# A change to a kernel

A Trainium2 kernel in raw Bass. Each change is traced through the code before it is run; then its result is given, and at the end why.

## The inputs

From the reference program:

~~~python
D_MODEL = 1024
BATCH = 1
SEQ = 512
DEPTH = 1
GRID_W = 64
CTX_LEN = 256
D_MIX = D_MODEL
D_REC = D_MIX // 2
D_ATT = D_MIX - D_REC
HEAD_DIM = 64
N_ATT_HEADS = D_ATT // HEAD_DIM
N_REC_BLOCKS = 8
REC_BLOCK = D_REC // N_REC_BLOCKS
CONV_W = 4
CONV_PAD_LEFT = 2
LRU_C = 8.0
WIN_ROWS = 8
WIN_COLS = 16
D_FF = 2816
N_MOD = 9
RES_W_FFN = 0.5
EPS = 1e-6
NEG_INF = -1e30
C_RG = D_REC
C_Q = 2 * D_REC
C_K = C_Q + D_ATT
C_V = C_K + D_ATT
D_IN = C_V + D_ATT
kernel_name = "hybrid_rglru_natten_macaron_dit_layer"
_drawn_inputs = setup_inputs
def setup_inputs(seed: int = 0) -> dict:
    key = jax.random.key(seed)
    ks = jax.random.split(key, 24)
    nrm = jax.random.normal
    f32 = jnp.float32
    lam_u = jax.random.uniform(ks[20], (DEPTH, 2, D_REC), f32, 0.9, 0.999)
    a0 = lam_u ** (1.0 / LRU_C)
    return {
        "x": nrm(ks[0], (BATCH, SEQ, D_MODEL), f32),
        "c": nrm(ks[1], (BATCH, D_MODEL), f32),
        "ctx": nrm(ks[2], (BATCH, CTX_LEN, D_MODEL), f32),
        "c_ctx": nrm(ks[3], (D_MODEL,), f32),
        "w_mod": nrm(ks[4], (DEPTH, D_MODEL, N_MOD * D_MODEL), f32) * D_MODEL ** -0.5,
        "b_mod": nrm(ks[5], (DEPTH, N_MOD * D_MODEL), f32) * 0.02,
        "norm_pre": 1.0 + 0.05 * nrm(ks[6], (DEPTH, 3, D_MODEL), f32),
        "norm_post": 1.0 + 0.05 * nrm(ks[7], (DEPTH, 3, D_MODEL), f32),
        "ffn1_w_gu": nrm(ks[8], (DEPTH, D_MODEL, 2 * D_FF), f32) * D_MODEL ** -0.5,
        "ffn1_w_down": nrm(ks[9], (DEPTH, D_FF, D_MODEL), f32) * D_FF ** -0.5,
        "ffn2_w_gu": nrm(ks[10], (DEPTH, D_MODEL, 2 * D_FF), f32) * D_MODEL ** -0.5,
        "ffn2_w_down": nrm(ks[11], (DEPTH, D_FF, D_MODEL), f32) * D_FF ** -0.5,
        "w_in": nrm(ks[12], (DEPTH, D_MODEL, D_IN), f32) * D_MODEL ** -0.5,
        "w_out": nrm(ks[13], (DEPTH, D_MIX, D_MODEL), f32) * D_MIX ** -0.5,
        "conv_w": nrm(ks[14], (DEPTH, CONV_W, D_REC), f32) * CONV_W ** -0.5,
        "conv_b": nrm(ks[15], (DEPTH, D_REC), f32) * 0.02,
        "lru_wa": nrm(ks[16], (DEPTH, 2, N_REC_BLOCKS, REC_BLOCK, REC_BLOCK), f32) * REC_BLOCK ** -0.5,
        "lru_ba": nrm(ks[17], (DEPTH, 2, D_REC), f32) * 0.02,
        "lru_wx": nrm(ks[18], (DEPTH, 2, N_REC_BLOCKS, REC_BLOCK, REC_BLOCK), f32) * REC_BLOCK ** -0.5,
        "lru_bx": nrm(ks[19], (DEPTH, 2, D_REC), f32) * 0.02,
        "lru_lambda": jnp.log(a0) - jnp.log1p(-a0),
        "na_rpb": nrm(ks[21], (DEPTH, N_ATT_HEADS, 2 * WIN_ROWS - 1, 2 * WIN_COLS - 1), f32) * 0.1,
    }
def setup_inputs(seed=0):
    import zlib
    import numpy as np
    out = dict(_drawn_inputs(seed))
    spreads = {}
    factors = {'conv_b': 3.67, 'lru_ba': 49.223, 'lru_bx': 8.0, 'na_rpb': 50.909}
    for name, (base, spread) in spreads.items():
        noise = np.random.default_rng([zlib.crc32(name.encode()), seed]).standard_normal(out[name].shape)
        drawn = base * np.exp(spread * noise) if base else spread * noise
        out[name] = __import__('jax').numpy.asarray(drawn.astype(out[name].dtype))
    for name, factor in factors.items():
        out[name] = (out[name] * factor).astype(out[name].dtype)
    return out
~~~

## The kernel

This version passes the check below. Parts that the changes do not touch are left out, as marked.

~~~python
from contextlib import ExitStack
import concourse.bass as bass
from concourse import mybir
F32 = mybir.dt.float32
F32R = mybir.dt.float32r
ALU = mybir.AluOpType
ACT = mybir.ActivationFunctionType
AX_X = mybir.AxisListType.X
P = 128
D = 1024
KC = D // P
HALF_D = D // 2
LAT, CTX = 512, 256
TOK = LAT + CTX
NLT, NCT = LAT // P, CTX // P
NTT = NLT + NCT
# ... lines 17 to 19 left out
REC = 512
RC = REC // P
GRID_W, ROWS = 64, 8
NH, DH = 8, 64
HPAIRS = NH // 2
QCOLS = 16
KCOLS = 32
NBLK = GRID_W // QCOLS
KSTART = [0, 8, 24, 32]
LOCK = ROWS * KCOLS
UNITS = 2 * NBLK
# ... lines 31 to 34 left out
SLOTS = 6
PADW = 776
# ... lines 37 to 46 left out
N_ALT, N_IN, N_OUT = 16, 20, 8
T_GATE = 2 * N_ALT
T_OUT = T_GATE + (N_IN - N_ALT)
N_MIX = T_OUT + N_OUT
# ... lines 51 to 64 left out
RAW = U_FFN1
def mix_use(n):
    return MIX[n % SLOTS], U_MIX[MIX[n % SLOTS]] + n // SLOTS
def step_tile(n):
    return 2 * n if n < N_ALT else T_GATE + n - N_ALT
def known(v):
    return isinstance(v, int)
def build(nc, x, c, ctx_in, c_ctx, w_mod, b_mod, norm_pre, norm_post, w_gu1, w_dn1, w_gu2, w_dn2,
# ... lines 73 to 81 left out
    rpb_full = nc.dram_tensor("rpb_full", (3, P, NH, LOCK), F32, kind="Internal").ap()
    with ExitStack() as ctx:
        base = 16512
        ctx.enter_context(nc.sbuf_tensor("fence", [P, (229344 - base) // 4], F32))
        def at(name, off, shape, dt=F32):
            return nc.alloc_sbuf_tensor_at(name, shape, dt, offset=base + off)
        YX_O = 0
        HH_O = YX_O + 4 * NTT * D
        HL_O = HH_O + 4 * KC * TOK
        W_O = HL_O + 4 * KC * TOK
        M_O = W_O + 3 * SLOTS * 4 * D
        S_O = M_O + 62656
        YX = at("YX", YX_O, [P, NTT, D])
        HH = at("HH", HH_O, [P, KC, TOK], F32R)
        HL = at("HL", HL_O, [P, KC, TOK], F32R)
        WR = at("WR", W_O, [P, SLOTS, D])
        WH = at("WH", W_O + SLOTS * 4 * D, [P, SLOTS, D], F32R)
        WL = at("WL", W_O + 2 * SLOTS * 4 * D, [P, SLOTS, D], F32R)
# ... lines 100 to 120 left out
        XR = at("XR", M_O, [P, RC, PADW])
        T = at("T", M_O + 12416, [P, 3, SCANW])
        Q = at("Q", M_O + 21696, [P, HPAIRS, LAT])
        K = at("K", M_O + 29888, [P, HPAIRS, TOK])
        V = at("V", M_O + 42176, [P, HPAIRS, TOK])
        GR = at("GR", M_O + 54464, [P, RC, LAT])
        XC = at("XC", M_O + 54464, [P, SCANW])
        T3 = at("T3", M_O + 54464 + 3104, [P, SCANW])
# ... lines 129 to 136 stand in the diff
        YR6 = at("YR6", M_O + 42176, [P, 6, LAT], F32R)
        YR7 = [at(f"YR7_{j}", HL_O + 4 * TOK * (6 + j), [P, LAT], F32R) for j in range(2)]
        YRH = [YR6[:, j, :] for j in range(4)]
        YRL = [YR6[:, 4, :], YR6[:, 5, :], YR7[0][:, :], YR7[1][:, :]]
        YAH = at("YAH", M_O, [P, HPAIRS, LAT], F32R)
        YAL = at("YAL", M_O + 54464, [P, HPAIRS, LAT], F32R)
# ... lines 143 to 155 stand in the diff
        def small(name, shape, dt=F32):
            t = at(name, so[0], shape, dt)
            n = 4
            for v in shape[1:]:
# ... lines 160 to 163 left out
        IDENT = small("IDENT", [P, P])
        MOD = small("MOD", [P, 72, 2])
# ... lines 166 to 169 left out
        APRE = small("APRE", [P, KC, 2])
# ... lines 171 to 177 left out
        NMX = small("NMX", [P, UNITS])
        DEN = small("DEN", [P, UNITS])
        RDEN = small("RDEN", [P, UNITS])
        PS = ctx.enter_context(nc.psum_tensor("PS", [P, 8, 512], F32))
        def sem(name):
            return ctx.enter_context(nc.semaphore(name))
        landed, hi_made, lo_made, used = ([sem(f"{n}{i}") for i in range(SLOTS)]
# ... lines 185 to 188 left out
        c_in, rows_in, rpb_zeroed, rpb_put, rpb_spread, bias_in, gw_in, stored = (sem(n) for n in (
            "c_in", "rows_in", "rpb_zeroed", "rpb_put", "rpb_spread", "bias_in", "gw_in", "stored"))
        zero_set, ident_set, mhalf_set, y_zeroed, gw_zeroed, pads_zeroed, ones_set = (sem(n) for n in (
            "zero_set", "ident_set", "mhalf_set", "y_zeroed", "gw_zeroed", "pads_zeroed", "ones_set"))
        c_turned, rows_turned, c1_made, c2_made, cs_made, c4_hi, c4_made, lam_abs, lam_exp, logc_made = (sem(n) for n in (
            "c_turned", "rows_turned", "c1_made", "c2_made", "cs_made", "c4_hi", "c4_made", "lam_abs", "lam_exp", "logc_made"))
        mrow_act, mrow_dve, mod01_turned, mod01_made, a_made, mod_own, mod_hi, mod_lo, mod_red, mod_made, mod78_made = (
            sem(n) for n in ("mrow_act", "mrow_dve", "mod01_turned", "mod01_made", "a_made", "mod_own", "mod_hi",
                             "mod_lo", "mod_red", "mod_made", "mod78_made"))
        sq_pre, sq_post, rstd_pre, rstd_post, pool_own, dve_own = (sem(n) for n in (
            "sq_pre", "sq_post", "rstd_pre", "rstd_post", "pool_own", "dve_own"))
        dg_made, turned, h_hi, h_32, h_lo, h_lo_c = (sem(n) for n in (
            "dg_made", "turned", "h_hi", "h_32", "h_lo", "h_lo_c"))
        silu_made, au_made, a_hi, a_lo = ([sem(f"{n}{r}") for r in range(2)] for n in (
            "silu_made", "au_made", "a_hi", "a_lo"))
        y_ready, y_added, diag_made, grow_ps, grow_made, ysum, yg_pool, yg_dve, resid, onesr_set = (sem(n) for n in (
            "y_ready", "y_added", "diag_made", "grow_ps", "grow_made", "ysum", "yg_pool", "yg_dve", "resid",
# ... lines 206 to 215 stand in the diff
        PRE_C, POST_C = [0, 12, 22], [6, 18, 26]
        PRE_N, POST_N = [0, NTT, 2 * NTT], [0, NTT, NTT + NLT]
        def dg(n):
            return DG5 if n == 2 else DG
        def h32(n, k):
# ... lines 221 to 228 stand in the diff
        def added_before(n):
            return n * PAIRS * 2 * NTT
        def token_halves(ntok):
            w = 384 if ntok == TOK else 512
            return [(j, slice(w * j, w * j + w), w) for j in range(ntok // w)]
        block = ctx.enter_context(nc.Block())
        @block.sync
        def _(sp):
            def load(s, u, src):
                if not known(u) or u > RAW[s]:
                    sp.wait_ge(lo_made[s], u - RAW[s])
                elif u:
                    sp.wait_ge(used[s], u)
                dst = WR[:, s, :]
                if len(src.shape) == 3:
                    dst = dst.rearrange("p (k n) -> p k n", n=src.shape[2])
# ... lines 245 to 308 left out
            def spread_bias(i):
                sp.wait_ge(rpb_put, 16 * ROWS)
                for v, first in ((0, 31), (1, 23), (2, 15)):
                    for e in range(2):
                        src = rpb_rows[:, :, :, bass.ds(i * -2 + first - e, KCOLS)].rearrange("q h r x -> q (h r) x")
                        dst = rpb_full[v, bass.ds(i * 16 + 8 * e, 8)].rearrange("q h (r x) -> q (h r) x", x=KCOLS)
# ... lines 315 to 321 left out
            for t in range(NTT):
                if t >= 2:
                    sp.wait_ge(resid, t - 1)
                sp.dma_start(XST[:, t % 2, :], x_t[t] if t < NLT else ctx_t[t - NLT]).then_inc(xst_in[t % 2], 16)
# ... lines 326 to 328 left out
            sp.wait_ge(gw_zeroed, 1)
            for g, w in ((0, lru_wa), (1, lru_wx)):
                src = w.rearrange("l d (c two) i j -> (l two) i (d c) j", two=2)
                for h in range(2):
                    dst = GW[DH * h:DH * h + DH, g].rearrange("p d c n -> p (d c) n")[:, :, DH * h:DH * h + DH]
                    sp.dma_start(dst, src[h]).then_inc(gw_in, 16)
            for t in range(6, 29):
                mix_load(t)
            s, u = mix_use(step_tile(11))
            sp.wait_ge(used[s], u + 1)
# ... lines 339 to 350 stand in the diff
                sp.wait_ge(resid, POST_N[2] + t + 1)
                sp.dma_start(out_t[t], YX[:, t, :]).then_inc(stored, 16)
            sp.wait_ge(stored, 16 * NLT)
        @block.scalar
        def _(act):
            def make_hi(s, u):
# ... lines 357 to 359 left out
                nc.scalar.activation(WH[:, s, :], WR[:, s, :], ACT.Copy).then_inc(hi_made[s], 1)
            squares = []
            def square(src, junk, col, done):
# ... lines 363 to 365 left out
                nc.scalar.activation(junk, src, ACT.Square, scale=D ** -0.5, accum_out=SS[:, col:col + 1]).then_inc(done, 1)
            def h_full(n):
                for k in range(KC):
# ... lines 369 to 377 left out
                    ins = nc.scalar.activation(h32(n, k)[:, 0:LAT], PS[:, b, 0:LAT], ACT.Identity,
                                               bias=MOD[:, m, 0:1], scale=APRE[:, k, 0:1])
                    if PRE_T[n] == NTT:
                        ins = nc.scalar.activation(h32(n, k)[:, LAT:TOK], PS[:, b + 1, 0:CTX], ACT.Identity,
                                                   bias=MOD[:, m, 1:2], scale=APRE[:, k, 1:2])
# ... lines 383 to 491 left out
            def rec_unit(r):
# ... lines 493 to 496 left out
                nc.scalar.activation(T[:, 0, :].rearrange("p (h w) -> p h w", h=2), PS[:, 4:6, 0:HSW],
                                     ACT.Sigmoid, bias=C2[:, R_BA + j:R_BA + j + 1]).then_inc(r_sig, 1)
                nc.scalar.activation(T[:, 1, :].rearrange("p (h w) -> p h w", h=2), PS[:, 6:8, 0:HSW],
                                     ACT.Sigmoid, bias=C2[:, R_BX + j:R_BX + j + 1]).then_inc(x_sig, 1)
                act.wait_ge(r_sig, r + 1)
                nc.scalar.activation(T[:, 2, :], T[:, 0, :], ACT.Exp, scale=LOGC[:, j:j + 1])
                nc.scalar.activation(T3[:, :], T[:, 0, :], ACT.Tanh, scale=LOGC[:, j:j + 1]).then_inc(r_at, 1)
                act.wait_ge(om_made, r + 1)
                nc.scalar.activation(T[:, 0, :], T[:, 0, :], ACT.Sqrt, scale=-1.0).then_inc(root, 1)
# ... lines 506 to 512 stand in the diff
                    rec_unit(REC_STEP[n])
                if n >= N_ALT:
                    if n == N_ALT:
                        act.wait_ge(scanned, 2 * RC)
# ... lines 517 to 553 stand in the diff
                make_hi(s, U_FFN2[s])
            h_full(2)
# ... lines 556 to 559 left out
        def _(pool):
# ... lines 561 to 565 left out
            def make_lo(s, u):
                pool.wait_ge(hi_made[s], u - RAW[s] + 1)
                nc.gpsimd.tensor_tensor(WL[:, s, :], WR[:, s, :], WH[:, s, :].bitcast(F32),
                                        ALU.subtract).then_inc(lo_made[s], 1)
# ... lines 570 to 635 left out
            pool.wait_ge(scanned, 2 * RC)
            nc.gpsimd.memset(ONES5[:, :], 1.0).then_inc(ones_set, 1)
            after_own(nc.gpsimd.memset(MASK[:, :, :], 0.0))
            def window(v, x0, n, base_, step, cm):
                part = MASK[:, v, x0:x0 + n]
                after_own(nc.gpsimd.affine_select(out=part, in_=part, compare_op=ALU.is_ge, fill=NEG, base=base_,
                                                  pattern=[[step, n]], channel_multiplier=cm))
            window(0, 0, 16, 64 + 7, 8, -1)
            window(0, 16, 16, 56 - 128, -8, 1)
            window(1, 0, 32, 7, 8, -1)
# ... lines 646 to 662 stand in the diff
                make_lo(s, U_FFN2[s])
            pool.wait_ge(turned, 3 * KC)
# ... lines 665 to 669 left out
        def _(pe):
            def turn(n, chunks):
                last = PRE_T[n] - 1
                def part(k, tiles):
                    for t in tiles:
                        bank, col = (2 * (k % 4), t) if t < NLT else (2 * (k % 4) + 1, t - NLT)
                        pe.wait_ge(dg_made, PRE_N[n] + t + 1)
                        ins = nc.tensor.matmul(PS[:, bank, col * P:col * P + P], YX[:, t, k * P:k * P + P],
                                               dg(n)[:, t, :], start=True, stop=True)
# ... lines 679 to 685 stand in the diff
                    part(k, [last] if k in early else range(last + 1)).then_inc(turned, 1)
            def project(s, halves, banks, wait_k=None):
# ... lines 688 to 699 left out
            def three(out_ps, lh, ll, rh, rl, first, last):
                nc.tensor.matmul(out_ps, lh, rh, start=first, stop=False)
                nc.tensor.matmul(out_ps, lh, rl, start=False, stop=False)
                return nc.tensor.matmul(out_ps, ll, rh, start=False, stop=last)
            def ffn(n, uses, B, A, Dn):
# ... lines 705 to 737 left out
                with pe.Fori(0, PAIRS, 1) as i:
                    pe.wait_ge(au_made[1], i + cb + 1)
                    up(1, i + 1, 0)
                    for q in range(2):
# ... lines 742 to 748 stand in the diff
                                c0 = 4 * m + 2 * r
                                nc.tensor.matmul(PS[:, 7, c0:c0 + 2], MH[:, r, m * P:m * P + P], ONESR[:, :],
                                                 start=True, stop=False)
                                ins = nc.tensor.matmul(PS[:, 7, c0:c0 + 2], ML[:, r, m * P:m * P + P], ONESR[:, :],
                                                       start=False, stop=True)
                        ins.then_inc(mod_red, 1)
                    for j in range(nj):
                        if n == 0 and j == 3:
                            pe.wait_ge(mod_made, i + 1)
# ... lines 758 to 763 stand in the diff
                    pe.wait_ge(lo_made[Dn[q]], uses[Dn[q]] - RAW[Dn[q]] + PAIRS + 1)
                for r in range(2):
                    pe.wait_ge(a_lo[r], cb + PAIRS + 1)
                for j in range(nj):
                    if j >= 4 and j % 2 == 0:
                        pe.wait_ge(ysum, n * NTT + j // 2 - 1)
# ... lines 770 to 803 left out
            nc.tensor.transpose(PS[:, 3, 0:N_R2], R2[0:N_R2, :], IDENT[0:N_R2, 0:N_R2]).then_inc(rows_turned, 1)
            pe.wait_ge(mrow_act, 1)
            pe.wait_ge(mrow_dve, 1)
            for m in range(2 * KC):
                ins = nc.tensor.transpose(PS[:, 4, 2 * m:2 * m + 2], MROW[0:2, m * P:m * P + P], IDENT[0:2, 0:2])
            ins.then_inc(mod01_turned, 1)
            pe.wait_ge(c2_made, 1)
            turn(0, (1,))
            pe.wait_ge(mod01_made, 1)
# ... lines 813 to 819 stand in the diff
            both = [lat, (1, slice(LAT, TOK), CTX)]
            for n in range(N_IN):
                s, u = mix_use(step_tile(n))
                pe.wait_ge(lo_made[s], u - RAW[s] + 1)
                if 2 <= n < N_ALT + 2:
                    pe.wait_ge(proj_out, n - 1)
                elif n >= N_ALT + 2:
                    pe.wait_ge(gelu_out, n - N_ALT - 1)
# ... lines 828 to 830 left out
                if n < N_ALT:
                    s, u = mix_use(step_tile(n) + 1)
                    pe.wait_ge(lo_made[s], u - RAW[s] + 1)
# ... lines 834 to 855 left out
                    ins.then_inc(gates, 1)
            pe.wait_ge(gelu_out, N_IN - N_ALT)
# ... lines 858 to 864 stand in the diff
                        src = V[:, t, k0:k0 + P]
                    else:
                        src = V[:, t, LAT + (j - 8) * P:LAT + (j - 7) * P]
                    ins = nc.tensor.transpose(PS[:, j % 4, t * P:t * P + P], src, IDENT[:, :])
                ins.then_inc(vt, 1)
# ... lines 870 to 929 stand in the diff
                ins.then_inc(used[s], 1)
            for t in range(NLT):
                tk = slice(t * P, t * P + P)
                for half in range(2):
                    col = slice(half * HALF_D, half * HALF_D + HALF_D)
                    for k in range(4):
                        s, u = mix_use(T_OUT + 4 + k)
                        if t == 0 and half == 0:
                            pe.wait_ge(lo_made[s], u - RAW[s] + 1)
# ... lines 939 to 941 left out
            pe.wait_ge(wo_done, NLT)
            for k in range(4):
                pe.nop().then_inc(used[mix_use(T_OUT + 4 + k)[0]], 1)
# ... lines 945 to 947 left out
        def _(dve):
# ... lines 949 to 1018 left out
            def post(n):
                tiles = POST_T[n]
                yb = {0: PAIRS * 2 * NTT, 2: (PAIRS + 1) * 2 * NTT + PAIRS * 2 * NLT}.get(n)
                def rest(q):
                    dve.wait_ge(rstd_post, POST_N[n] + q + 1)
                    c0 = POST_C[n] + q
                    if n == 1:
                        yg = YX[:, NLT + q % 2, :]
                        dve.wait_ge(yg_dve, yg_b + q + 1)
                    else:
                        yg = YG[:, q % 2, :]
                        if q % 2 == 0:
                            dve.wait_ge(yg_pool, yg_pb + q // 2 + 1)
                        else:
                            dve.wait_ge(yg_dve, yg_b + q // 2 + 1)
                    x0 = YX[:, q, :]
                    if n == 0:
                        dve.wait_ge(xst_in[q % 2], 16 * (q // 2 + 1))
                        x0 = XST[:, q % 2, :]
                    nc.vector.scalar_tensor_tensor(out=YX[:, q, :], in0=yg, scalar=RS[:, c0:c0 + 1], in1=x0, op0=ALU.mult,
                                                   op1=ALU.add).then_inc(resid, 1)
                def next_diagonal(q):
                    dve.wait_ge(rstd_pre, PRE_N[n + 1] + q + 1)
                    c0 = PRE_C[n + 1] + q
                    nc.vector.tensor_scalar(dg(n + 1)[:, q, :], IDENT[:, :], RS[:, c0:c0 + 1], None,
                                            ALU.mult).then_inc(dg_made, 1)
                yg_b, yg_pb = (0, NTT // 2, NTT // 2 + NLT)[n], (0, 0, NTT // 2)[n]
                for t in range(tiles):
                    if n == 1:
                        if t == 0:
                            dve.wait_ge(grow_made, n + 1)
# ... lines 1050 to 1052 left out
                        nc.vector.tensor_tensor(YX[:, NLT + t % 2, :], PS[:, 2 * t:2 * t + 2, :].rearrange("p a n -> p (a n)"),
                                                GROW5[:, :], ALU.mult).then_inc(yg_dve, 1)
                        if t >= 1:
                            next_diagonal(t - 1)
                        rest(t)
                        continue
                    dve.wait_ge(y_ready, yb + 2 * t + 2)
                    b = 4 + 2 * (t % 2)
# ... lines 1061 to 1070 stand in the diff
                        else:
# ... lines 1072 to 1077 stand in the diff
                    rest(tiles - 1)
                if n < 2:
                    next_diagonal(tiles - 1)
            dve.wait_ge(ident_set, 1)
            for t in range(NTT):
                dve.wait_ge(rstd_pre, t + 1)
                nc.vector.tensor_scalar(DG[:, t, :], IDENT[:, :], RS[:, PRE_C[0] + t:PRE_C[0] + t + 1], None,
                                        ALU.mult).then_inc(dg_made, 1)
            dve.wait_ge(used[M01[-1]], U_FFN1[M01[-1]])
            nc.vector.tensor_copy(MROW[0:2, D:2 * D].rearrange("p (a n) -> p a n", a=2), PS[0:2, 6:8, :]).then_inc(mrow_dve, 1)
# ... lines 1088 to 1116 left out
            nc.vector.scalar_tensor_tensor(out=LOGC[:, :], in0=acc, scalar=-2.0 * LRU_C, in1=mn, op0=ALU.mult,
                                           op1=ALU.add).then_inc(logc_made, 1)
# ... lines 1119 to 1126 left out
            def project_out(n):
                s, u = mix_use(step_tile(n))
                dve.wait_ge(used[s], u + 1)
                g, t, b = n // 4, n % 4, 2 * (n % 2)
                if n == 0:
                    dve.wait_ge(pads_zeroed, 1)
# ... lines 1133 to 1144 stand in the diff
                dve.wait_ge(used[s], u + 1)
                m = M8[:, (n % 2) * KC:(n % 2) * KC + KC, :]
                p4 = PS[:, 7, 0:32].rearrange("p (m a h) -> p m a h", a=2, h=2)
                if n < 2:
                    bm = C1[:, R_BMOD + 56 + (n % 2) * KC:R_BMOD + 56 + (n % 2) * KC + KC].unsqueeze(2)
# ... lines 1150 to 1152 left out
                nc.vector.tensor_tensor(m, p4[:, :, :, 1], m, ALU.add).then_inc(mod78_made, 1)
                dve.wait_ge(mod78_made, n + 1)
            def conv(cc):
# ... lines 1156 to 1158 left out
                dve.wait_ge(proj_out, cc + 1)
# ... lines 1160 to 1167 left out
            def rec_unit(r):
# ... lines 1169 to 1180 left out
                def part(t, lo, n):
                    v = t[:, lo:lo + n]
                    return v if d == 0 else v[:, ::-1]
                last = CTX0 + (CTX - 1 if d == 0 else 0)
                after_own(nc.vector.tensor_tensor_scan(part(hs, CTX0, CTX), part(a, CTX0, CTX), part(u, CTX0, CTX), 0.0,
                                                       ALU.mult, ALU.add))
                if d == 0:
                    nc.vector.tensor_tensor_scan(y, a[:, 0:LAT], u[:, 0:LAT], hs[:, last:last + 1],
                                                 ALU.mult, ALU.add).then_inc(scanned, 1)
                else:
# ... lines 1191 to 1193 left out
                    nc.vector.tensor_tensor(y, y, hs[:, 0:LAT], ALU.add).then_inc(scanned, 1)
# ... lines 1195 to 1202 left out
                    if r % 2 == 1 and r < 7:
                        conv(r // 2 + 1)
# ... lines 1205 to 1251 stand in the diff
            diagonal(2, 1, DIAG2, 0.5)
            post(2)
# ... lines 1254 to 1271 left out
~~~

## The check

Each version is built for the chip and then run in the instruction-level simulator with its race detector on. The run must end, and the outputs must be finite and agree with the reference within bounds. A version can fail by a data race, a semaphore race, a deadlock, NaN or inf, wrong values, a read of memory that it has not written, or a refusal by the build. The simulator fills memory that was never written with NaN and refuses most reads of bytes that still belong to an earlier tile.

## Change 1, to the kernel above

~~~diff
--- before.py
+++ after.py
@@ -129,8 +129,14 @@
         GW = at("GW", YX_O + 4 * NLT * D, [P, 2, 2, RC, P])
         HHf = at("HHf", HH_O, [P, KC, TOK])
         HLf = at("HLf", HL_O, [P, KC, TOK])
-        VB = HHf[:, :, 0:LAT]
-        VC = HLf[:, 0:2, 0:LAT]
+        VCL = at("VCL", W_O + 2 * 4 * D, [P, 2, LAT], F32R)
+        def v_hi(j, cols):
+            return HH[:, j, cols] if j < 8 else HL[:, j - 8, cols]
+        def v_lo(j, off, n):
+            if j >= 8:
+                return VCL[:, j - 8, off:off + n] if known(off) else VCL[:, j - 8, bass.ds(off, n)]
+            w, s, o = (WH, WL)[j // 4], 4 + (j % 4) // 2, off + LAT * (j % 2)
+            return w[:, s, o:o + n] if known(off) else w[:, s, bass.ds(o, n)]
         BIAS3 = HHf[:, :, LAT:TOK]
         BIAS0 = HLf[:, :, LAT:TOK]
         BIASM = HLf[:, 2:6, 0:LAT]
@@ -143,13 +149,17 @@
         GROW5 = at("GROW5", M_O + 8192, [P, D])
         DIAG5 = at("DIAG5", M_O + 12416, [P, 1, KC, P])
         PR = at("PR", M_O + 12416, [P, 2, LOCK + CTX])
-        PT = at("PT", M_O + 16512, [P, 2, LOCK + CTX])
+        PTH = at("PTH", M_O + 16512, [P, 2, LOCK + CTX], F32R)
+        PTL = at("PTL", W_O + 3 * 4 * D, [P, 2, LOCK + CTX], F32R)
         JUNK5 = at("JUNK5", M_O + 16512, [P, D])
         ONES5 = at("ONES5", M_O + 20608, [P, P])
         MASK = at("MASK", M_O + 21120, [P, 3, KCOLS])
-        QS = at("QS", YX_O + 4 * NLT * D, [P, LAT])
-        KS = at("KS", YX_O + 4 * NLT * D + 2048, [P, TOK])
-        ON = at("ON", YX_O + 4 * NLT * D + 5120, [P, NBLK, P])
+        qk_at = [W_O + 4 * 4 * D, W_O]
+        QH = [at(f"QH{e}", qk_at[e], [P, LAT], F32R) for e in range(2)]
+        QL = [at(f"QL{e}", qk_at[e] + 2048, [P, LAT], F32R) for e in range(2)]
+        KH = [at(f"KH{e}", qk_at[e] + 4096, [P, TOK], F32R) for e in range(2)]
+        KL = [at(f"KL{e}", YX_O + 4 * NLT * D + 3072 * e, [P, TOK], F32R) for e in range(2)]
+        ON = at("ON", YX_O + 4 * NLT * D + 6144, [P, NBLK, P])
         DG5 = at("DG5", M_O + 34816, [P, NLT, P])
         H5 = at("H5", M_O + 38080, [P, 2, LAT])
         so = [S_O]
@@ -206,10 +216,10 @@
             "onesr_set"))
         proj_out, gelu_out, xc_made, gates, r_sig, x_sig, r_at, om_made, root, scanned = (sem(n) for n in (
             "proj_out", "gelu_out", "xc_made", "gates", "r_sig", "x_sig", "r_at", "om_made", "root", "scanned"))
-        vt, vt_act, vt_dve, mask_own, bias_made, yr_f, yr_hi, yr_lo = (sem(n) for n in (
-            "vt", "vt_act", "vt_dve", "mask_own", "bias_made", "yr_f", "yr_hi", "yr_lo"))
-        qs_made, ks_made, scores, biased, maxed, exps, pt_ps, pt_made, pv, inverted, on_made, ot, ya_hi, ya_lo = (
-            sem(n) for n in ("qs_made", "ks_made", "scores", "biased", "maxed", "exps", "pt_ps", "pt_made", "pv",
+        vt, vt_hi, vt_lo, biasm_in, bias_made, biasm_made, mask_set, yr_f, yr_hi, yr_lo = (sem(n) for n in (
+            "vt", "vt_hi", "vt_lo", "biasm_in", "bias_made", "biasm_made", "mask_set", "yr_f", "yr_hi", "yr_lo"))
+        qk_hi, qk_made, scores, biased, maxed, exps, pt_ps, pt_hi, pt_lo, pv, inverted, on_made, ot, ya_hi, ya_lo = (
+            sem(n) for n in ("qk_hi", "qk_made", "scores", "biased", "maxed", "exps", "pt_ps", "pt_hi", "pt_lo", "pv",
                              "inverted", "on_made", "ot", "ya_hi", "ya_lo"))
         wo_done = sem("wo_done")
         PRE_T, POST_T = [NTT, NTT, NLT], [NTT, NLT, NLT]
@@ -221,8 +231,6 @@
             return SG[:, k % 2, :] if n < 2 else H5[:, k % 2, :]
         def y_acc(n, t):
             return YX[:, t, :] if n == 0 else Y2[:, t, :]
-        def v_dst(j):
-            return VB[:, j, :] if j < 8 else VC[:, j - 8, :]
         def ffn_counts(n):
             ntok = TOK if n == 0 else LAT
             return ntok, 2 * ntok // P, n * (FC // 2), n * (PAIRS + 1) * 2 * NTT
@@ -339,12 +347,13 @@
             sp.wait_ge(rpb_spread, 16 * 3 * QCOLS)
             sp.dma_start(BIAS0, rpb_full[0]).then_inc(bias_in, 16)
             sp.dma_start(BIAS3, rpb_full[2]).then_inc(bias_in, 16)
-            for t in range(29, N_MIX - 2):
+            for t in range(29, T_OUT + 4):
                 mix_load(t)
             s, u = mix_use(step_tile(N_IN - 1))
             sp.wait_ge(used[s], u + 1)
-            sp.dma_start(BIASM, rpb_full[1].rearrange("p (a h) n -> p a (h n)", h=2)).then_inc(bias_in, 16)
-            for t in range(N_MIX - 2, N_MIX):
+            sp.dma_start(BIASM, rpb_full[1].rearrange("p (a h) n -> p a (h n)", h=2)).then_inc(biasm_in, 16)
+            sp.wait_ge(pv, HPAIRS * UNITS)
+            for t in range(T_OUT + 4, N_MIX):
                 mix_load(t)
             ffn_loads(1, w_gu2, w_dn2, U_FFN2, B2, A2, D2)
             for t in range(NLT):
@@ -506,7 +515,7 @@
             t_hi = 6
             act.wait_ge(logc_made, 1)
             for n in range(N_IN):
-                while t_hi <= step_tile(n) + 6 and t_hi < N_MIX - 2:
+                while t_hi <= step_tile(n) + 6 and t_hi < T_OUT + 4:
                     make_hi(*mix_use(t_hi))
                     t_hi += 1
                 if n in REC_STEP:
@@ -517,37 +526,42 @@
                     s, u = mix_use(step_tile(n))
                     act.wait_ge(used[s], u + 1)
                     nc.scalar.activation(GR[:, n - N_ALT, :], PS[:, 2 * (n % 2), :], ACT.Gelu_apprx_tanh).then_inc(gelu_out, 1)
-            for j in range(0, 10, 2):
+            for j in range(10):
                 act.wait_ge(vt, j + 1)
-                nc.scalar.activation(v_dst(j), PS[:, j % 4, :], ACT.Copy).then_inc(vt_act, 1)
+                nc.scalar.activation(v_hi(j, slice(0, LAT)), PS[:, j % 4, :], ACT.Copy).then_inc(vt_hi, 1)
             for j in range(RC):
                 act.wait_ge(yr_f, j + 1)
                 nc.scalar.activation(YRH[j], XR[:, j, 2:2 + LAT], ACT.Copy).then_inc(yr_hi, 1)
             act.wait_ge(yr_lo, RC)
             grow_out(1, [(GROW5[:, :], 4)])
-            with act.Fori(0, HPAIRS, 1) as p:
-                nc.scalar.activation(QS[:, :], Q[:, bass.ds(p, 1), :].rearrange("p a n -> p (a n)"), ACT.Copy,
-                                     scale=DH ** -0.5).then_inc(qs_made, 1)
+            with act.Fori(0, HPAIRS // 2, 1) as i:
+                ub = i * (2 * UNITS)
                 def exponentials(u):
-                    act.wait_ge(maxed, p * UNITS + u + 1)
+                    act.wait_ge(maxed, ub + u + 1)
                     if u >= 2:
-                        act.wait_ge(pt_ps, p * UNITS + u - 1)
-                    nc.scalar.activation(PR[:, u % 2, :], PS[:, u % 2, :], ACT.Exp, bias=NMX[:, u:u + 1],
-                                         accum_out=DEN[:, u:u + 1]).then_inc(exps, 1)
-                def transposed(u):
-                    act.wait_ge(pt_ps, p * UNITS + u + 1)
+                        act.wait_ge(pt_ps, ub + u - 1)
+                    nc.scalar.activation(PR[:, u % 2, :], PS[:, u % 2, :], ACT.Exp, bias=NMX[:, u % UNITS:u % UNITS + 1],
+                                         accum_out=DEN[:, u % UNITS:u % UNITS + 1]).then_inc(exps, 1)
+                def transposed_hi(u):
+                    act.wait_ge(pt_ps, ub + u + 1)
                     if u >= 2:
-                        act.wait_ge(pv, p * UNITS + u - 1)
-                    nc.scalar.activation(PT[:, u % 2, :], PS[:, 2 + u % 2, :], ACT.Copy).then_inc(pt_made, 1)
+                        act.wait_ge(pv, ub + u - 1)
+                    nc.scalar.activation(PTH[:, u % 2, :], PS[:, 2 + u % 2, :], ACT.Copy).then_inc(pt_hi, 1)
+                def output_hi(e):
+                    act.wait_ge(ot, i * 2 + e + 1)
+                    nc.scalar.activation(YAH[:, bass.ds(i * 2 + e, 1), :].rearrange("p a (r c) -> p (a c) r", r=ROWS),
+                                         PS[:, 6 + e, :].rearrange("p (c r) -> p c r", r=ROWS), ACT.Copy).then_inc(ya_hi, 1)
                 exponentials(0)
-                for u in range(1, UNITS):
-                    exponentials(u)
-                    transposed(u - 1)
-                transposed(UNITS - 1)
-                act.wait_ge(ot, p + 1)
-                nc.scalar.activation(YAH[:, bass.ds(p, 1), :].rearrange("p a (r c) -> p (a c) r", r=ROWS),
-                                     PS[:, 6, :].rearrange("p (c r) -> p c r", r=ROWS), ACT.Copy).then_inc(ya_hi, 1)
-            for t in (N_MIX - 2, N_MIX - 1):
+                exponentials(1)
+                for u in range(2 * UNITS):
+                    transposed_hi(u)
+                    if u + 2 < 2 * UNITS:
+                        exponentials(u + 2)
+                    if u == UNITS + 1:
+                        output_hi(0)
+                output_hi(1)
+            act.wait_ge(pv, HPAIRS * UNITS)
+            for t in range(T_OUT + 4, N_MIX):
                 make_hi(*mix_use(t))
             post_squares(1)
             for s in B2 + A2:
@@ -646,17 +660,35 @@
             window(1, 0, 32, 120, -8, 1)
             window(2, 0, 16, 7 - 64, 8, -1)
             window(2, 16, 16, 184 - 128, -8, 1)
-            for t in range(35, T_OUT + 2):
+            nc.gpsimd.memset(DEN[:, :], 0.0).then_inc(mask_set, 1)
+            pool.wait_ge(bias_in, 32)
+            for v, b in ((0, BIAS0), (2, BIAS3)):
+                view = b.rearrange("p a (r x) -> p a r x", x=KCOLS)
+                m = MASK[:, v, :].unsqueeze(1).unsqueeze(1).broadcast_to([P, NH, ROWS, KCOLS])
+                nc.gpsimd.tensor_tensor(view, view, m, ALU.add).then_inc(bias_made, 1)
+            make_lo(*mix_use(35))
+            def heads(p):
+                e = p % 2
+                if p >= 2:
+                    pool.wait_ge(scores, UNITS * (p - 1))
+                else:
+                    for s in ((4, 5), (0, 1))[e]:
+                        pool.wait_ge(lo_made[s], mix_use((35, T_OUT + 3)[e])[1] - RAW[s] + 1)
+                nc.gpsimd.tensor_copy(QH[e][:, :], Q[:, p, :])
+                nc.gpsimd.tensor_copy(KH[e][:, :], K[:, p, :]).then_inc(qk_hi, 1)
+                pool.wait_ge(qk_hi, p + 1)
+                nc.gpsimd.tensor_tensor(QL[e][:, :], Q[:, p, :], QH[e][:, :].bitcast(F32), ALU.subtract)
+                nc.gpsimd.tensor_tensor(KL[e][:, :], K[:, p, :], KH[e][:, :].bitcast(F32), ALU.subtract).then_inc(qk_made, 1)
+            pool.wait_ge(proj_out, N_ALT)
+            heads(0)
+            for t in range(T_OUT, T_OUT + 4):
                 make_lo(*mix_use(t))
-            pool.wait_ge(bias_in, 48)
-            for v, b in ((0, BIAS0), (2, BIAS3), (1, BIASM)):
-                view = b.rearrange("p a (r x) -> p a r x", x=KCOLS)
-                n1, n2 = view.shape[1], view.shape[2]
-                m = MASK[:, v, :].unsqueeze(1).unsqueeze(1).broadcast_to([P, n1, n2, KCOLS])
-                nc.gpsimd.tensor_tensor(view, view, m, ALU.add).then_inc(bias_made, 1)
-            for t in range(T_OUT + 2, T_OUT + 6):
-                make_lo(*mix_use(t))
-            for t in (N_MIX - 2, N_MIX - 1):
+            for j in range(RC):
+                pool.wait_ge(yr_hi, j + 1)
+                nc.gpsimd.tensor_tensor(YRL[j], XR[:, j, 2:2 + LAT], YRH[j].bitcast(F32), ALU.subtract).then_inc(yr_lo, 1)
+            for p in range(1, HPAIRS):
+                heads(p)
+            for t in range(T_OUT + 4, N_MIX):
                 make_lo(*mix_use(t))
             post(1)
             for s in B2 + A2:
@@ -679,7 +711,13 @@
                     return ins
                 early = [k for k in chunks if k < 4] if n else []
                 for k in early:
-                    part(k, range(last))
+                    if n == 1 and k == 2:
+                        pe.wait_ge(ysum, NTT)
+                    if n == 2:
+                        pe.wait_ge(yg_dve, NTT // 2 + k + 1)
+                    part(k, range(last - 1))
+                for k in early:
+                    part(k, [last - 1])
                 for k in chunks:
                     if k >= 4:
                         pe.wait_ge(h_32, n * KC + k - 3)
@@ -742,7 +780,7 @@
                         pe.wait_ge(lo_made[Dn[q]], i + uses[Dn[q]] - RAW[Dn[q]] + 1)
                     for r in range(2):
                         pe.wait_ge(a_lo[r], i + cb + 1)
-                    if n == 0:
+                    def reduce_mod():
                         pe.wait_ge(mod_lo, i + 1)
                         for m in range(4):
                             for r in range(2):
@@ -758,6 +796,8 @@
                         if j >= 4:
                             pe.wait_ge(y_added, i * nj + ab + j - 3)
                         down_unit(j, i, 4 + j % 4).then_inc(y_ready, 1)
+                        if n == 0 and j == 0:
+                            reduce_mod()
                     pe.wait_ge(y_added, i * nj + ab + nj - 2)
                     up(0, i + 1, 4)
                 for q in range(2):
@@ -813,7 +853,6 @@
             turn(0, range(2, KC))
             ffn(0, U_FFN1, B1, A1, D1)
             pe.wait_ge(grow_made, 1)
-            pe.wait_ge(ysum, NTT)
             turn(1, range(KC))
             pe.wait_ge(h_32, 2 * KC)
             lat = (0, slice(0, LAT), LAT)
@@ -858,7 +897,7 @@
             pe.wait_ge(mod78_made, N_ALT)
             for j in range(10):
                 if j >= 4:
-                    pe.wait_ge((vt_act, vt_dve)[j % 2], (j - 4) // 2 + 1)
+                    pe.wait_ge(vt_lo, j - 3)
                 for t in range(HPAIRS):
                     if j < 8:
                         k0 = ROWS * KSTART[j // 2] + P * (j % 2)
@@ -870,60 +909,67 @@
             pe.wait_ge(r_sig, 2 * RC)
             grow(1, 1, 4, ONES5, DIAG5, 2)
             pe.wait_ge(x_sig, 2 * RC)
-            pe.wait_ge(vt_act, 5)
-            pe.wait_ge(vt_dve, 5)
-            pe.wait_ge(bias_made, 3)
-            pe.wait_ge(grow_made, 2)
-            with pe.Fori(0, HPAIRS, 1) as p:
+            pe.wait_ge(vt_lo, 10)
+            with pe.Fori(0, HPAIRS // 2, 1) as i:
+                ub = i * (2 * UNITS)
                 def score(u):
-                    b, h = u // 2, u % 2
+                    e, b, h = u // UNITS, u % UNITS // 2, u % 2
                     ph = slice(DH * h, DH * h + DH)
+                    if u % UNITS == 0:
+                        pe.wait_ge(qk_made, i * 2 + e + 1)
                     if u >= 2:
-                        pe.wait_ge(exps, p * UNITS + u - 1)
-                    q = QS[ph, b * P:b * P + P]
-                    kl = KS[ph, ROWS * KSTART[b]:ROWS * KSTART[b] + LOCK]
-                    nc.tensor.matmul(PS[:, u % 2, 0:LOCK], q, kl, start=True, stop=True)
-                    nc.tensor.matmul(PS[:, u % 2, LOCK:LOCK + CTX], q, KS[ph, LAT:TOK], start=True,
-                                     stop=True).then_inc(scores, 1)
+                        pe.wait_ge(exps, ub + u - 1)
+                    q = slice(b * P, b * P + P)
+                    for dst, keys in ((0, slice(ROWS * KSTART[b], ROWS * KSTART[b] + LOCK)), (LOCK, slice(LAT, TOK))):
+                        n = keys.stop - keys.start
+                        ins = three(PS[:, u % 2, dst:dst + n], QH[e][ph, q], QL[e][ph, q], KH[e][ph, keys],
+                                    KL[e][ph, keys], True, True)
+                    ins.then_inc(scores, 1)
                 def weighted_sum(u):
-                    b, h = u // 2, u % 2
-                    pe.wait_ge(pt_made, p * UNITS + u + 1)
+                    e, b, h = u // UNITS, u % UNITS // 2, u % 2
+                    if u == 0:
+                        pe.wait_ge(grow_made, 2)
+                    pe.wait_ge(pt_lo, ub + u + 1)
                     if u >= 2:
-                        pe.wait_ge(on_made, p * UNITS + u - 1)
+                        pe.wait_ge(on_made, ub + u - 1)
                     for j in range(4):
-                        v = (VB[:, 2 * b + j, :] if j < 2 else VC[:, j - 2, :])[:, bass.ds(p * P + DH * h, DH)]
-                        ins = nc.tensor.matmul(PS[:, 4 + h, DH * b:DH * b + DH],
-                                               PT[:, u % 2, j * P:j * P + P], v, start=(j == 0), stop=(j == 3))
+                        r = 2 * b + j if j < 2 else 6 + j
+                        off = i * (2 * P) + P * e + DH * h
+                        k = slice(j * P, j * P + P)
+                        ins = three(PS[:, 4 + h, DH * b:DH * b + DH], PTH[:, u % 2, k], PTL[:, u % 2, k],
+                                    v_hi(r, bass.ds(off, DH)), v_lo(r, off, DH), j == 0, j == 3)
                     ins.then_inc(pv, 1)
-                pe.wait_ge(qs_made, p + 1)
-                pe.wait_ge(ks_made, p + 1)
+                def turn_output(e):
+                    pe.wait_ge(on_made, ub + UNITS * (e + 1))
+                    if e == 1:
+                        pe.wait_ge(ya_lo, i * 2 + 1)
+                    for b in range(NBLK):
+                        ins = nc.tensor.transpose(PS[:, 6 + e, b * P:b * P + P], ON[:, b, :], IDENT[:, :])
+                    ins.then_inc(ot, 1)
                 score(0)
                 score(1)
-                for u in range(UNITS):
-                    pe.wait_ge(exps, p * UNITS + u + 1)
+                for u in range(2 * UNITS):
+                    pe.wait_ge(exps, ub + u + 1)
                     for j in range(4):
                         ins = nc.tensor.transpose(PS[:, 2 + u % 2, j * P:j * P + P], PR[:, u % 2, j * P:j * P + P],
                                                   IDENT[:, :])
                     ins.then_inc(pt_ps, 1)
-                    if u + 2 < UNITS:
+                    if u + 2 < 2 * UNITS:
                         score(u + 2)
+                    if u == UNITS + 1:
+                        turn_output(0)
                     if u:
                         weighted_sum(u - 1)
-                weighted_sum(UNITS - 1)
-                for b in range(NBLK):
-                    pe.wait_ge(on_made, p * UNITS + 2 * b + 2)
-                    ins = nc.tensor.transpose(PS[:, 6, b * P:b * P + P], ON[:, b, :], IDENT[:, :])
-                ins.then_inc(ot, 1)
+                weighted_sum(2 * UNITS - 1)
+                turn_output(1)
             pe.wait_ge(yr_lo, RC)
             for k in range(4):
                 s, u = mix_use(T_OUT + k)
                 pe.wait_ge(lo_made[s], u - RAW[s] + 1)
-                for j in (7, 5, 0, 1, 2, 3, 4, 6):
+                for j in range(8):
                     t, half = j // 2, j % 2
-                    if k == 0 and j == 4:
-                        pe.wait_ge(on_made, HPAIRS * UNITS)
-                    if k == 0 and j == 6:
-                        pe.wait_ge(ya_lo, HPAIRS)
+                    if k == 0 and j >= 6:
+                        pe.wait_ge(ya_lo, HPAIRS - 7 + j)
                     tk = slice(t * P, t * P + P)
                     col = slice(half * HALF_D, half * HALF_D + HALF_D)
                     ins = three(PS[:, j, :], YRH[k][:, tk], YRL[k][:, tk], WH[:, s, col], WL[:, s, col], k == 0, False)
@@ -1061,10 +1107,6 @@
                     y = y_acc(n // 2, t)
                     y2 = y.rearrange("p (a n) -> p a n", a=2)
                     nc.vector.tensor_tensor(y2, y2, PS[:, b:b + 2, :], ALU.add).then_inc(ysum, 1)
-                    if t >= 1:
-                        if t >= 2 and n < 2:
-                            next_diagonal(t - 2)
-                        rest(t - 1)
                     if t % 2 == 1:
                         if t >= 3:
                             dve.wait_ge(resid, POST_N[n] + t - 1)
@@ -1072,6 +1114,10 @@
                             dve.wait_ge(grow_made, n + 1)
                         dve.wait_ge(ysum, t + 1 + (NTT if n == 2 else 0))
                         nc.vector.tensor_tensor(YG[:, 1, :], y, GROW[:, 0 if t < NLT else 1, :], ALU.mult).then_inc(yg_dve, 1)
+                    if t >= 2 and n < 2:
+                        next_diagonal(t - 2)
+                    if t >= 1:
+                        rest(t - 1)
                 if n != 1:
                     if n < 2:
                         next_diagonal(tiles - 2)
@@ -1133,12 +1179,15 @@
                 if g == 0:
                     nc.vector.tensor_copy(XR[:, t, 2:2 + LAT], PS[:, b, :])
                     ins = nc.vector.tensor_copy(XR[:, t, 2 + CTX0:2 + CTX0 + CTX], PS[:, b + 1, 0:CTX])
+                elif g == 3:
+                    ins = nc.vector.tensor_scalar(Q[:, t, :].rearrange("p (c r) -> p r c", r=ROWS),
+                                                  PS[:, b, :].rearrange("p (r c) -> p r c", r=ROWS), DH ** -0.5, None,
+                                                  ALU.mult)
                 else:
-                    dst = (K, V, Q)[g - 1]
+                    dst = (K, V)[g - 1]
                     ins = nc.vector.tensor_copy(dst[:, t, 0:LAT].rearrange("p (c r) -> p r c", r=ROWS),
                                                 PS[:, b, :].rearrange("p (r c) -> p r c", r=ROWS))
-                    if g < 3:
-                        ins = nc.vector.tensor_copy(dst[:, t, LAT:TOK], PS[:, b + 1, 0:CTX])
+                    ins = nc.vector.tensor_copy(dst[:, t, LAT:TOK], PS[:, b + 1, 0:CTX])
                 ins.then_inc(proj_out, 1)
             def mod78_add(n):
                 s, u = mix_use(step_tile(n) + 1)
@@ -1205,47 +1254,73 @@
             diagonal(1, 1, DIAG5, 1.0)
             dve.wait_ge(h_32, 2 * KC)
             a_columns(2)
-            for j in range(1, 10, 2):
-                dve.wait_ge(vt, j + 1)
-                nc.vector.tensor_copy(v_dst(j), PS[:, j % 4, :]).then_inc(vt_dve, 1)
             dve.wait_ge(scanned, 2 * RC)
             for j in range(RC):
+                y = XR[:, j, 2:2 + LAT]
                 dve.wait_ge(gelu_out, j + 1)
-                nc.vector.tensor_tensor(XR[:, j, 2:2 + LAT], XR[:, j, 2:2 + LAT], GR[:, j, :], ALU.mult).then_inc(yr_f, 1)
-            for j in range(RC):
-                dve.wait_ge(yr_hi, j + 1)
-                nc.vector.tensor_tensor(YRL[j], XR[:, j, 2:2 + LAT], YRH[j].bitcast(F32), ALU.subtract).then_inc(yr_lo, 1)
-            dve.wait_ge(bias_made, 3)
-            with dve.Fori(0, HPAIRS, 1) as p:
-                nc.vector.tensor_copy(KS[:, :], K[:, bass.ds(p, 1), :].rearrange("p a n -> p (a n)")).then_inc(ks_made, 1)
+                nc.vector.tensor_tensor(y, y, GR[:, j, :], ALU.mult).then_inc(yr_f, 1)
+            for j in range(10):
+                if j == 8:
+                    s, u = mix_use(T_OUT)
+                    dve.wait_ge(lo_made[s], u - RAW[s] + 1)
+                dve.wait_ge(vt_hi, j + 1)
+                nc.vector.tensor_tensor(v_lo(j, 0, LAT), PS[:, j % 4, :], v_hi(j, slice(0, LAT)).bitcast(F32),
+                                        ALU.subtract).then_inc(vt_lo, 1)
+            dve.wait_ge(biasm_in, 16)
+            dve.wait_ge(mask_set, 1)
+            view = BIASM.rearrange("p a (r x) -> p a r x", x=KCOLS)
+            m = MASK[:, 1, :].unsqueeze(1).unsqueeze(1).broadcast_to([P, HPAIRS, 2 * ROWS, KCOLS])
+            nc.vector.tensor_tensor(view, view, m, ALU.add).then_inc(biasm_made, 1)
+            dve.wait_ge(biasm_made, 1)
+            dve.wait_ge(bias_made, 2)
+            s, u = mix_use(T_OUT + 1)
+            dve.wait_ge(lo_made[s], u - RAW[s] + 1)
+            with dve.Fori(0, HPAIRS // 2, 1) as i:
+                ub = i * (2 * UNITS)
                 def row_max(u):
-                    b, h = u // 2, u % 2
-                    dve.wait_ge(scores, p * UNITS + u + 1)
+                    e, b, h = u // UNITS, u % UNITS // 2, u % 2
+                    dve.wait_ge(scores, ub + u + 1)
                     if b in (0, 3):
-                        bias = (BIAS0 if b == 0 else BIAS3)[:, bass.ds(p * 2 + h, 1), :].rearrange("p a n -> p (a n)")
+                        bias = (BIAS0 if b == 0 else BIAS3)[:, bass.ds(i * 4 + 2 * e + h, 1), :].rearrange("p a n -> p (a n)")
                     else:
-                        bias = BIASM[:, bass.ds(p, 1), :].rearrange("p a n -> p (a n)")[:, LOCK * h:LOCK * h + LOCK]
+                        bias = BIASM[:, bass.ds(i * 2 + e, 1), :].rearrange("p a n -> p (a n)")[:, LOCK * h:LOCK * h + LOCK]
                     s = PS[:, u % 2, 0:LOCK].rearrange("p (x r) -> p x r", r=ROWS)
                     nc.vector.tensor_tensor(s, s, bias.rearrange("p (r x) -> p x r", r=ROWS), ALU.add).then_inc(biased, 1)
-                    dve.wait_ge(biased, p * UNITS + u + 1)
-                    nc.vector.tensor_reduce(NMX[:, u:u + 1], PS[:, u % 2, :], AX_X, ALU.max, negate=True).then_inc(maxed, 1)
+                    dve.wait_ge(biased, ub + u + 1)
+                    c0 = u % UNITS
+                    nc.vector.tensor_reduce(NMX[:, c0:c0 + 1], PS[:, u % 2, :], AX_X, ALU.max, negate=True).then_inc(maxed, 1)
+                def transposed_lo(u):
+                    dve.wait_ge(pt_hi, ub + u + 1)
+                    nc.vector.tensor_tensor(PTL[:, u % 2, :], PS[:, 2 + u % 2, :], PTH[:, u % 2, :].bitcast(F32),
+                                            ALU.subtract).then_inc(pt_lo, 1)
                 def normed(u):
-                    b, h = u // 2, u % 2
-                    dve.wait_ge(pv, p * UNITS + u + 1)
-                    nc.vector.reciprocal(RDEN[:, u:u + 1], DEN[:, u:u + 1]).then_inc(inverted, 1)
-                    dve.wait_ge(inverted, p * UNITS + u + 1)
+                    e, b, h = u // UNITS, u % UNITS // 2, u % 2
+                    c0 = u % UNITS
+                    dve.wait_ge(pv, ub + u + 1)
+                    if u == UNITS:
+                        dve.wait_ge(ot, i * 2 + 1)
+                    nc.vector.reciprocal(RDEN[:, c0:c0 + 1], DEN[:, c0:c0 + 1]).then_inc(inverted, 1)
+                    dve.wait_ge(inverted, ub + u + 1)
                     nc.vector.tensor_scalar(ON[:, b, DH * h:DH * h + DH], PS[:, 4 + h, DH * b:DH * b + DH],
-                                            RDEN[:, u:u + 1], None, ALU.mult).then_inc(on_made, 1)
-                for u in range(UNITS + 2):
-                    if u < UNITS:
-                        row_max(u)
-                    if u >= 2:
-                        normed(u - 2)
-                dve.wait_ge(ya_hi, p + 1)
-                ap = YAL[:, bass.ds(p, 1), :].rearrange("p a (r c) -> p (a c) r", r=ROWS)
-                hi = YAH[:, bass.ds(p, 1), :].rearrange("p a (r c) -> p (a c) r", r=ROWS).bitcast(F32)
-                nc.vector.tensor_tensor(ap, PS[:, 6, :].rearrange("p (c r) -> p c r", r=ROWS), hi,
-                                        ALU.subtract).then_inc(ya_lo, 1)
+                                            RDEN[:, c0:c0 + 1], None, ALU.mult).then_inc(on_made, 1)
+                def output_lo(e):
+                    dve.wait_ge(ya_hi, i * 2 + e + 1)
+                    ap = YAL[:, bass.ds(i * 2 + e, 1), :].rearrange("p a (r c) -> p (a c) r", r=ROWS)
+                    hi = YAH[:, bass.ds(i * 2 + e, 1), :].rearrange("p a (r c) -> p (a c) r", r=ROWS).bitcast(F32)
+                    nc.vector.tensor_tensor(ap, PS[:, 6 + e, :].rearrange("p (c r) -> p c r", r=ROWS), hi,
+                                            ALU.subtract).then_inc(ya_lo, 1)
+                row_max(0)
+                row_max(1)
+                for u in range(2 * UNITS):
+                    transposed_lo(u)
+                    if u + 2 < 2 * UNITS:
+                        row_max(u + 2)
+                    if u:
+                        normed(u - 1)
+                    if u == UNITS + 2:
+                        output_lo(0)
+                normed(2 * UNITS - 1)
+                output_lo(1)
             post(1)
             h_high(2)
             ffn(1, U_FFN2, B2, A2)
~~~

### Trace

1. Hunks in order.
 - V high halves move to HH/HL as F32R. V low halves go to WH/WL slots 4,5 and VCL (WR slot 2).
 - PTH replaces PT and PTL takes WR slot 3. QH/QL/KH take WR slots 4,5 and 0,1. KL and ON take YX tiles 4,5.
 - Semaphores are renamed, and `v_dst` goes.
 - SP splits BIASM onto `biasm_in` and delays tiles 40..43 behind `pv`.
 - ACT makes hi halves up to tile 39, then all ten V copies, then two heads pairs per trip.
 - Pool gets `mask_set`, `heads` and the `yr_lo` work.
 - PE `turn` splits its early part, `reduce_mod` moves after j==0, and `ysum` moves.
 - PE attention uses `three`, and the projection order becomes 0..7.
 - DVE `post` is reordered, Q is scaled in `project_out`, and the attention loop is rewritten.

2. Bytes. A slot is 4096.
 - VCL is 2*512*4 = 4096, exactly WR slot 2. PTL is 4096, WR slot 3.
 - QH+QL+KH is 2048+2048+3072 = 7168, inside two slots.
 - KL is 2*3072 = 6144. ON follows with 2048, ending at 8192, the end of YX tile 5.
 - PTH ends at 20608, where ONES5 starts. Nothing overlaps inside the new set.

3. Are the borrowed WR slots free?
 - Pool waits `lo_made` for slots 4,5 at tile 35's use and for slots 0,1 at T_OUT+3's. DVE waits T_OUT's before VCL and T_OUT+1's before PTL.
 - The table MIX and the U_MIX counts are left out. The four waits agree with one map (T_OUT and T_OUT+1 in slots 2,3; T_OUT+2,3 in 0,1; 34,35 in 4,5).
 - Under that map the raw bytes have been read by both make_hi and make_lo.
 - Refills of tiles 40..43 follow `sp.wait_ge(pv, HPAIRS * UNITS)`, 32, and PE gives 16 per trip over 2 trips. ACT waits the same before writing WH 4,5.

4. Are WH/WL 4,5 still weights when `v_lo` is written? `vt` comes after `gelu_out` 4 and `mod78_made` 16, so the steps using tiles 34,35 are finished. HH's latent columns are free by the same waits. BIAS0 and BIAS3 use columns LAT:TOK only, disjoint from the V halves.

5. Could the startup deadlock?
 - Pool: scanned, masks, `bias_in` 32, lo 35, heads(0) on `proj_out` 16, lo 36..39, `yr_lo`.
 - SP's two bias DMAs need step 11 only. ACT at n=19 has reached min(35+6, 39), so hi 36..39 exist.
 - DVE j=8 needs lo 36, which Pool reaches without DVE's V work. PE's vt j>=4 needs `vt_lo` j-3, in DVE order.
 - `yr_hi` follows vt 10, then Pool's `yr_lo` frees ACT. No cycle.

6. YRH/YRL overlay V. ACT waits vt 10 before the first YRH, and Pool waits `yr_hi`. YAH and GROW5 over XR follow `act.wait_ge(yr_lo, RC)`, and Pool now owns that increment after its read of XR.

7. Heads.
 - heads(2) reuses the e=0 buffers after `scores` 8, and heads(3) reuses e=1 after 16. By the Trainium skill's TensorE page matmuls complete in program order, so score 7's increment covers head pair 0.
 - The pool subtraction reads QH after `qk_hi`, carried by the later KH copy. Both instructions touch the same partitions per core, and the Trainium skill's GPSIMD page has each core finish its share before the next, so QH is written.
 - K, Q are complete at `proj_out` 16, and Q carries the 0.125 scale once, since ACT's scaling copy is gone.

8. PSUM by hand.
 - score(2) waits exps 1, and bank 0 has been read. transposes(2) in bank 2 follow weighted_sum(0), which waited `pt_lo` 1, so both readers are done. weighted_sum(2) waits `on_made` 1.
 - At u=9, turn_output(0) waits `on_made` 8, made by DVE at its u=8 from pv 8, issued by PE at u=8. DVE's normed(8) then waits `ot`.
 - ACT's exponentials(11) needs row_max(11), which precedes normed(8). output_lo(0) at u=10 gets ya_hi from ACT u=9. The middle is live.
 - Last: normed(15), then turn_output(1) on `on_made` 16.

9. Second trip, where the u<2 guards are absent. score(0) follows PE's exps 16. PR is covered by ACT's pt_ps 16. PTH follows ACT's wait on ot for e=1, after the last weighted sum. ON is covered by DVE's wait on `ya_hi` 2. Bank 6 is covered by turn_output(1)'s `ya_lo` 1, and bank 7 by `ya_lo` 3.

10. DEN, NMX, RDEN by u%8. exponentials(8) waits maxed 9, issued after normed(4), while normed(0) read DEN[0]. NMX[0] is rewritten after scores 9, after exps 7. The `memset(DEN)` precedes DVE's loop through `mask_set`.

11. Accumulation. Each `three` starts once per group. The two score groups share a bank but run one after the other, so the bit clearing described by the Trainium skill's PSUM page hurts neither. Later `j` groups in banks 4,5 are also sequential. V rows are 2b, 2b+1, 8, 9, matching the ten transposes.

12. BIAS. `bias_made` reaches 2 and DVE waits 2. BIASM is loaded after step 19's `used`, its only waiter is DVE at 16, and its mask view is [P,4,16,32], matching `broadcast_to`. PE need not wait, since it never reads bias.

13. Output projection. Banks 0,1 are after exps 32, 2,3 after `pt_lo` 32 and 4,5 after `on_made` 32. j=6 waits ya_lo 3 and j=7 waits 4, the two last readers.

14. `reduce_mod` after j=0. down_unit(0) writes bank 4 after both `a_lo` waits, which the move leaves ahead of it. Bank 7 still meets `mod_made` at j=3. Nothing in the down units feeds `mod_lo`.

15. `turn`. For n=1, chunks 0,1 use banks 0..3 and chunk 2 waits `ysum` 6 before bank 4, so the moved wait still covers post's banks 4..7. For n=2, chunk k waits `yg_dve` 3+k+1, the DVE read of banks 2k, 2k+1. ACT's square of tile 3 must also precede chunk 3; its lines are left out, so that ordering stays unproved.

16. `post`. At odd t>=3 the YG write waits resid t-1. rest(0..t-2) have been issued, giving exactly t-1, and rest(t-2) was the reader of YG slot 1. No self-wait arises.

17. Weighing. No printed line gives a fault. The riskiest new access is the reuse of weight slots for Q, K, V and PTL, closed by the `lo_made` waits, for the V halves in WH/WL by the waits of step 4, and by `pv` 32 before refills. The residual doubt is the hidden slot table and the square ordering in step 15. The forecast is a pass.

Verdict before the run: it passes the check (chance of passing: 75 in 100).

### Result

The version passed the check.

## Why change 1 passed

A near version failed with a data race:

~~~text
RaceCondition: Single-core race (core 0)
WRITE(YR7_0_89) without proper synchronization with prior op READ(HL_51) which is PE instruction #4279, but this WRITE is only synchronized with PE instructions through #4259.
Prior Instruction I-3934 :  PE Matmult out=[dt.float32@PS_set+1024:[[4096, 128], [1, 512]]] in=[dt.float32r@HL_51_set+4608:[[6144, 128], [1, 512]], dt.float32r@WH_53_set+5888:[[6144, 128], [1, 128]]] start_tensor_calc=False stop_tensor_calc=False tile_size=(128, 128) tile_position=(0, 0) 
[cut]
~~~

From that version to this one:

~~~diff
--- before.py
+++ after.py
@@ -527,9 +527,10 @@
                     act.wait_ge(used[s], u + 1)
                     nc.scalar.activation(GR[:, n - N_ALT, :], PS[:, 2 * (n % 2), :], ACT.Gelu_apprx_tanh).then_inc(gelu_out, 1)
-                    act.wait_ge(yr_f, n - N_ALT + 1)
-                    nc.scalar.activation(YRH[n - N_ALT], XR[:, n - N_ALT, 2:2 + LAT], ACT.Copy).then_inc(yr_hi, 1)
             for j in range(10):
                 act.wait_ge(vt, j + 1)
                 nc.scalar.activation(v_hi(j, slice(0, LAT)), PS[:, j % 4, :], ACT.Copy).then_inc(vt_hi, 1)
+            for j in range(RC):
+                act.wait_ge(yr_f, j + 1)
+                nc.scalar.activation(YRH[j], XR[:, j, 2:2 + LAT], ACT.Copy).then_inc(yr_hi, 1)
             act.wait_ge(yr_lo, RC)
             grow_out(1, [(GROW5[:, :], 4)])
@@ -683,4 +684,7 @@
             for t in range(T_OUT, T_OUT + 4):
                 make_lo(*mix_use(t))
+            for j in range(RC):
+                pool.wait_ge(yr_hi, j + 1)
+                nc.gpsimd.tensor_tensor(YRL[j], XR[:, j, 2:2 + LAT], YRH[j].bitcast(F32), ALU.subtract).then_inc(yr_lo, 1)
             for p in range(1, HPAIRS):
                 heads(p)
@@ -710,4 +714,6 @@
                     if n == 1 and k == 2:
                         pe.wait_ge(ysum, NTT)
+                    if n == 2:
+                        pe.wait_ge(yg_dve, NTT // 2 + k + 1)
                     part(k, range(last - 1))
                 for k in early:
@@ -905,5 +911,4 @@
             pe.wait_ge(x_sig, 2 * RC)
             pe.wait_ge(vt_lo, 10)
-            pe.wait_ge(grow_made, 2)
             with pe.Fori(0, HPAIRS // 2, 1) as i:
                 ub = i * (2 * UNITS)
@@ -923,4 +928,6 @@
                 def weighted_sum(u):
                     e, b, h = u // UNITS, u % UNITS // 2, u % 2
+                    if u == 0:
+                        pe.wait_ge(grow_made, 2)
                     pe.wait_ge(pt_lo, ub + u + 1)
                     if u >= 2:
@@ -1253,6 +1260,4 @@
                 dve.wait_ge(gelu_out, j + 1)
                 nc.vector.tensor_tensor(y, y, GR[:, j, :], ALU.mult).then_inc(yr_f, 1)
-                dve.wait_ge(yr_hi, j + 1)
-                nc.vector.tensor_tensor(YRL[j], y, YRH[j].bitcast(F32), ALU.subtract).then_inc(yr_lo, 1)
             for j in range(10):
                 if j == 8:
~~~

The easiest place to break is the `YRL` write. `YR7` lies at `HL_O + 4 * TOK * (6 + j)`, so `YRL[2]` and `YRL[3]` cover part of HL chunks 6 and 7, which PE still reads in the last gate step.

The near version's message names a write of `YR7_0` against a PE read at `HL_51_set+4608`. That is 6*768, chunk 6, with output in bank 2 and weights at 5888 = 5*1024 + 6*128, slot 5. Likely this is step 19, whose bank is 2*(19%2). There, DVE wrote `YRL[j]` after `gelu_out` j+1 and `yr_hi` j+1, and ACT's copy followed only `gelu_out` j+1 and `yr_f` j+1. For j=2 that covers step 18, not step 19; the message agrees: ordered through #4259, read #4279.

This version does the copies after `act.wait_ge(vt, j + 1)` up to 10. PE reaches `vt` only past `pe.wait_ge(gelu_out, N_IN - N_ALT)`, so step 19 is finished, and Pool writes `YRL` behind `yr_hi`. The rule, that an overlay written by another engine than its last reader needs a wait covering that reader, comes from the code and the message.

By the code the near version's early `YRH` copies would also overwrite V before its transposes (not run to a result). `vt` 10 prevents that too.

On a chip. No chip run of this version is shown, and a pass in the simulator leaves that open.

The trace in hindsight. The forecast was right. Steps 4 and 6 decided it: `gelu_out` 4 before `vt`, and `vt` 10 before `YRH`.

Step 6 is false in "YRH/YRL overlay V": only `YRH` and `YRL[0]`, `YRL[1]` do; `YRL[2]` and `YRL[3]` lie in HL chunks 6 and 7, the very hazard of the near version. The cited waits still close it.

Step 5 is false in "need step 11 only": the DMAs also follow `sp.wait_ge(rpb_spread, 16 * 3 * QCOLS)`, 768.

Step 3 guessed the slot map, and step 15 left the ACT square open, its lines being left out. The run raised no fault on either in the simulator; the message's slot 5 fits tile 35.

To carry over. When a write into an overlay is moved earlier, take each piece's byte address, find the last reader of the buffer under it, and check that the new wait covers that reader's final trip, not an earlier one.
